# A change to a kernel

A Trainium2 kernel in Tile. Each change is traced through the code before it is run; then its result is given, and at the end why.

## The inputs

From the reference program:

~~~python
D_MODEL = 1024
BATCH = 1
SEQ = 512
DEPTH = 1
MEM_LEN = 256
MOBA_HEADS = 8
MOBA_HEAD_DIM = 64
MOBA_BLOCK = 256
MOBA_TOPK = 3
FOX_HEADS = 8
FOX_HEAD_DIM = 64
MEM_HEADS = 4
MEM_HEAD_DIM = 128
Q_BLOCK = 128
ROPE_THETA = 500000.0
ROPE_FRACTION_DIV = 4
N_BRANCHES = 3
D_FF = ((-((-8 * D_MODEL) // 3)) + 255) // 256 * 256
NORM_EPS = 1e-6
MOBA_WIDTH = MOBA_HEADS * MOBA_HEAD_DIM
FOX_WIDTH = FOX_HEADS * FOX_HEAD_DIM
MEM_WIDTH = MEM_HEADS * MEM_HEAD_DIM
IN_SIZES = (MOBA_WIDTH,) * 3 + (FOX_WIDTH,) * 3 + (FOX_HEADS, MEM_WIDTH) + (D_MODEL,) * N_BRANCHES
D_IN = sum(IN_SIZES)
kernel_name = "hybrid_moba_fox_memory_layer"
_drawn_inputs = setup_inputs
def setup_inputs(seed: int = 0) -> dict:
    key = jax.random.key(seed)
    ks = jax.random.split(key, 24)
    L = DEPTH
    def normal(k, shape, scale):
        return jax.random.normal(k, shape, jnp.float32) * scale
    def gain(k, shape):
        return 1.0 + 0.1 * jax.random.normal(k, shape, jnp.float32)
    return {
        "x": normal(ks[0], (BATCH, SEQ, D_MODEL), 1.0),
        "mem": normal(ks[1], (BATCH, MEM_LEN, D_MODEL), 1.0),
        "g_mix": gain(ks[2], (L, D_MODEL)),
        "w_in": normal(ks[3], (L, D_MODEL, D_IN), D_MODEL ** -0.5),
        "b_forget": 4.0 + 0.5 * jax.random.normal(ks[4], (L, FOX_HEADS), jnp.float32),
        "g_q_moba": gain(ks[5], (L, MOBA_HEAD_DIM)),
        "g_k_moba": gain(ks[6], (L, MOBA_HEAD_DIM)),
        "g_q_fox": gain(ks[7], (L, FOX_HEAD_DIM)),
        "g_k_fox": gain(ks[8], (L, FOX_HEAD_DIM)),
        "g_q_mem": gain(ks[9], (L, MEM_HEAD_DIM)),
        "g_k_mem": gain(ks[10], (L, MEM_HEAD_DIM)),
        "g_mem": gain(ks[11], (L, D_MODEL)),
        "w_mem_kv": normal(ks[12], (L, D_MODEL, 2 * MEM_WIDTH), D_MODEL ** -0.5),
        "w_br_moba": normal(ks[13], (L, MOBA_WIDTH, D_MODEL), MOBA_WIDTH ** -0.5),
        "w_br_fox": normal(ks[14], (L, FOX_WIDTH, D_MODEL), FOX_WIDTH ** -0.5),
        "w_br_mem": normal(ks[15], (L, MEM_WIDTH, D_MODEL), MEM_WIDTH ** -0.5),
        "w_out": normal(ks[16], (L, D_MODEL, D_MODEL), D_MODEL ** -0.5),
        "g_ffn": gain(ks[17], (L, D_MODEL)),
        "w_gate": normal(ks[18], (L, D_MODEL, D_FF), D_MODEL ** -0.5),
        "w_up": normal(ks[19], (L, D_MODEL, D_FF), D_MODEL ** -0.5),
        "w_down": normal(ks[20], (L, D_FF, D_MODEL), D_FF ** -0.5),
    }
def setup_inputs(seed=0):
    import zlib
    import numpy as np
    out = dict(_drawn_inputs(seed))
    spreads = {}
    factors = {'g_q_moba': 5.983,
     'g_k_moba': 5.891,
     'g_q_fox': 4.584,
     'g_k_fox': 4.977,
     'g_q_mem': 8.0,
     'g_k_mem': 8.0,
     'g_mem': 6.234}
    for name, (base, spread) in spreads.items():
        noise = np.random.default_rng([zlib.crc32(name.encode()), seed]).standard_normal(out[name].shape)
        drawn = base * np.exp(spread * noise) if base else spread * noise
        out[name] = jnp.asarray(drawn.astype(out[name].dtype))
    for name, factor in factors.items():
        out[name] = (out[name] * factor).astype(out[name].dtype)
    return out
~~~

## The kernel

This version passes the check below.

~~~python
from collections import deque
from contextlib import ExitStack
import numpy as np
import concourse.bass as bass
import concourse.tile as tile
from concourse import mybir
from concourse._compat import with_exitstack
from concourse.masks import make_identity
F32 = mybir.dt.float32
F32R = mybir.dt.float32r
AF = mybir.ActivationFunctionType
OP = mybir.AluOpType
AX = mybir.AxisListType
P = 128
S = 512
NT = S // P
M = 256
MT = M // P
D = 1024
KD = D // P
DFF = 2816
KF = DFF // P
EPS = 1e-6
BIG = 1e30
SLOT = 1056
NSLOT = 47
Q_M, K_M, V_M, Q_F, K_F, V_F, Q_C, A_M, A_F, A_C = (
    0, 512, 1024, 1536, 2048, 2560, 3080, 3592, 4616, 5640)
PASSES = ((0, 0), (0, 1), (1, 0))
def f32(ap):
    return ap.bitcast(F32)
@with_exitstack
def hybrid_layer(ctx, tc, rope, x, mem, g_mix, w_in, b_forget, g_q_moba, g_k_moba, g_q_fox,
                 g_k_fox, g_q_mem, g_k_mem, g_mem, w_mem_kv, w_br_moba, w_br_fox, w_br_mem,
                 w_out, g_ffn, w_gate, w_up, w_down, out):
    nc = tc.nc
    act, dve, pool, pe = nc.scalar, nc.vector, nc.gpsimd, nc.tensor
    consts = ctx.enter_context(tc.tile_pool(name="consts", bufs=1))
    U = ctx.enter_context(tc.tile_pool(name="u", bufs=1))
    small = ctx.enter_context(tc.tile_pool(name="small", bufs=6))
    psum = ctx.enter_context(tc.tile_pool(name="psum", bufs=1, space=bass.MemoryType.PSUM))
    dram = ctx.enter_context(tc.tile_pool(name="dram", bufs=1, space=bass.MemoryType.DRAM))
    ctx.enter_context(tc.manual_schedule())
    def slot(name, dt=F32):
        return U.tile([P, SLOT], dt, name=name, tag="u", bufs=NSLOT)
    table = [None]
    def use_table(name):
        if table[0] != name:
            act.preload_act_table_set(name)
            table[0] = name
    halves = {}
    def half_slot(name):
        t = halves.pop(name, None)
        if t is not None:
            return t[:, 512:1024]
        halves[name] = t = slot(name)
        return t[:, :512]
    BANKS = {"m": 3, "a": 5}
    def bank(tag):
        return psum.tile([P, 512], F32, name="ps_" + tag, tag=tag, bufs=BANKS[tag])
    def sm(name, w, bufs=6):
        return small.tile([P, w], F32, name=name, tag=name, bufs=bufs)
    def dsrc(t, offset, pattern):
        return bass.AP(tensor=t.tensor, offset=t.offset + offset, ap=pattern)
    pieces = []
    def plan_cols(w, rows, ncols, col, width):
        for k in range(0, rows // P, 4):
            pieces.append((dsrc(w, k * P * ncols + col, [[ncols, P], [P * ncols, 4], [1, width]]),
                           4, width))
    DIN = w_in.shape[2]
    for c in (0, 256):
        plan_cols(w_mem_kv, D, 1024, c, 256)
    for c in (512, 768):
        plan_cols(w_mem_kv, D, 1024, c, 256)
    for c in (0, 256):
        plan_cols(w_in, D, DIN, Q_C + c, 256)
    def plan_gates(a, wb, chunks):
        for c in chunks:
            plan_cols(w_in, D, DIN, a + 256 * c, 256)
            plan_cols(wb, 512, D, 256 * c, 256)
    for b in (Q_M, K_M, V_M):
        plan_cols(w_in, D, DIN, b, 256)
    plan_gates(A_C, w_br_mem, (0, 1))
    for b in (Q_M, K_M, V_M):
        plan_cols(w_in, D, DIN, b + 256, 256)
    plan_gates(A_C, w_br_mem, (2, 3))
    plan_cols(w_in, D, DIN, V_F + 256, 264)
    plan_cols(w_in, D, DIN, Q_F + 256, 256)
    plan_cols(w_in, D, DIN, K_F + 256, 256)
    plan_gates(A_M, w_br_moba, (0, 1))
    for b in (Q_F, K_F, V_F):
        plan_cols(w_in, D, DIN, b, 256)
    plan_gates(A_M, w_br_moba, (2, 3))
    plan_gates(A_F, w_br_fox, (0, 1, 2, 3))
    for c in range(0, D, 256):
        plan_cols(w_out, D, D, c, 256)
    for c in range(0, DFF, 256):
        plan_cols(w_gate, D, DFF, c, 256)
        plan_cols(w_up, D, DFF, c, 256)
    for k in range(KF):
        pieces.append((dsrc(w_down, k * P * D, [[D, P], [1, D]]), 1, D))
    raws, split = {}, {}
    st = {"load": 0, "split": 0, "take": 0}
    RAW_AHEAD = 3
    def load_next():
        i = st["load"]
        if i >= len(pieces):
            return
        src, nk, w = pieces[i]
        r = slot("w_raw")
        dst = r[:, :nk * w] if nk == 1 else r[:, :nk * w].rearrange("p (k c) -> p k c", k=nk)
        nc.sync.dma_start(dst, src)
        raws[i] = r
        st["load"] += 1
    def split_next():
        i = st["split"]
        if i >= len(pieces):
            return
        _, nk, w = pieces[i]
        n = nk * w
        if i not in split:
            split[i] = slot("w_hi", F32R), slot("w_lo", F32R)
            c = slice(0, n // 2)
        else:
            c = slice(n // 2, n)
        r, (hi, lo) = raws[i], split[i]
        act.activation(hi[:, c], r[:, c], AF.Copy)
        pend.append(lambda: dve.tensor_tensor(lo[:, c], r[:, c], f32(hi[:, c]), op=OP.subtract))
        if c.start:
            run_pend()
            raws.pop(i)
            split[i] = tuple(t[:, :n].rearrange("p (k c) -> p k c", k=nk) for t in (hi, lo))
            st["split"] += 1
            load_next()
    def take(n):
        while st["split"] < st["take"] + n:
            split_next()
        run_pend()
        got = [split.pop(st["take"] + j) for j in range(n)]
        st["take"] += n
        return got
    side = deque()
    deferred = []
    pace = {"credit": 0.0, "ns": 0, "n": 0}
    QUANTUM = 1300
    AHEAD = 2
    pend = []
    def run_pend():
        for fn in pend:
            fn()
        pend.clear()
    def run_due():
        due = [d for d in deferred if d[0] <= 1]
        deferred[:] = [[d[0] - 1, d[1]] for d in deferred if d[0] > 1]
        for d in due:
            d[1]()
    def tick():
        if st["split"] < st["take"] + AHEAD:
            split_next()
        run_due()
        if side:
            pace["credit"] += side[0][0]
            while pace["credit"] >= 1 and side:
                pace["credit"] -= 1
                side.popleft()[1]()
        if not side:
            pace["credit"] = 0.0
        run_pend()
    def mm(ps, lhsT, rhs, n, start, stop):
        if pace["ns"] >= QUANTUM:
            pace["ns"] = 0
            tick()
        pe.matmul(ps, lhsT, rhs, start=start, stop=stop)
        pace["ns"] += n * 0.42
    def flush_side():
        while side:
            side.popleft()[1]()
            run_due()
            run_pend()
        for _ in range(2):
            run_due()
            run_pend()
    def beside(steps, rate):
        side.extend((rate, fn) for fn in steps)
    def later(n, fn):
        deferred.append([n, fn])
    def evac_split(hi, lo, src, scale=None, late=False):
        if scale is None:
            act.activation(hi, src, AF.Copy)
            def low():
                dve.tensor_tensor(lo, src, f32(hi), op=OP.subtract)
        else:
            act.activation(hi, src, AF.Copy, scale=scale)
            def low():
                dve.scalar_tensor_tensor(lo, src, scale, f32(hi), op0=OP.mult, op1=OP.subtract)
        if late:
            pend.append(low)
        else:
            low()
    def rsqrt(ss, inv_n, w, delay=0, rows=None, nh=1):
        v, y0, a, r = sm("rv", 16), sm("ry", 16), sm("ra", 16), sm("rr", 16)
        v, y0, a, r = v[:, :w], y0[:, :w], a[:, :w], r[:, :w]
        def by_rows(o, i):
            o3, i3 = (q.rearrange("p (t h) -> p t h", h=nh) for q in (o, i))
            dve.tensor_tensor(o3, i3, rows[:, :, None].to_broadcast([P, w // nh, nh]), op=OP.mult)
        def estimate():
            if rows is not None:
                by_rows(ss, ss)
                by_rows(ss, ss)
            dve.tensor_scalar(v, ss, inv_n, EPS, op0=OP.mult, op1=OP.add)
            use_table("natural_log_exp_and_others")
            act.activation(a, v, AF.Ln)
            act.activation(y0, a, AF.Exp, scale=-0.5)
        def newton():
            dve.tensor_tensor(a, y0, y0, op=OP.mult)
            dve.scalar_tensor_tensor(a, a, -0.5, v, op0=OP.mult, op1=OP.mult)
            dve.scalar_tensor_tensor(r, a, 1.5, y0, op0=OP.add, op1=OP.mult)
            if rows is not None:
                by_rows(r, r)
        if delay:
            later(delay, estimate)
            later(delay + 1, newton)
        else:
            estimate()
            newton()
        return r
    use_table("natural_log_exp_and_others")
    grow_mem = consts.tile([8, P], F32, name="grow_mem")
    nc.scalar.dma_start(grow_mem, g_mem.rearrange("o (k p) -> (o k) p", p=P))
    mem_h, x_t = [], []
    def load_mem(half):
        r = slot("mem_h")
        v = r[:, :1024].rearrange("p (t d) -> p t d", t=MT)
        nc.sync.dma_start(v, mem[0, :, half * 512:(half + 1) * 512].rearrange("(t p) d -> p t d", p=P))
        mem_h.append(v)
    def load_x():
        r = slot("x_t")
        t = len(x_t)
        nc.sync.dma_start(r[:, :D], x[0, t * P:(t + 1) * P, :])
        x_t.append(r)
    load_mem(0)
    load_next()
    load_mem(1)
    for _ in range(3):
        load_next()
    load_x()
    ident = consts.tile([P, P], F32, name="ident")
    make_identity(nc, ident)
    NG = 22
    GMIX, GFFN, GQF, GQM, GQC, GKF, GKM, GKC = 0, 8, 16, 17, 18, 19, 20, 21
    grow = consts.tile([NG, P], F32, name="grow")
    nc.sync.dma_start(grow[0:8], g_mix.rearrange("o (k p) -> (o k) p", p=P))
    nc.sync.dma_start(grow[8:16], g_ffn.rearrange("o (k p) -> (o k) p", p=P))
    for r, g in ((GQF, g_q_fox), (GQM, g_q_moba), (GKF, g_k_fox), (GKM, g_k_moba)):
        nc.sync.dma_start(grow[r:r + 1].rearrange("o (a d) -> o a d", a=2),
                            dsrc(g, 0, [[64, 1], [0, 2], [1, 64]]))
    nc.sync.dma_start(grow[GQC:GQC + 1], g_q_mem)
    nc.sync.dma_start(grow[GKC:GKC + 1], g_k_mem)
    load_x()
    rope_t = consts.tile([P, NT, 32], F32, name="rope_t")
    nc.gpsimd.dma_start(rope_t, rope)
    grot = consts.tile([P, 2, 16], F32, name="grot")
    nc.gpsimd.dma_start(grot[:, 0], dsrc(g_q_moba, 0, [[0, P], [1, 16]]))
    nc.gpsimd.dma_start(grot[:, 1], dsrc(g_k_moba, 0, [[0, P], [1, 16]]))
    bfor = consts.tile([P, 8], F32, name="bfor")
    nc.gpsimd.dma_start(bfor, dsrc(b_forget, 0, [[0, P], [1, 8]]))
    mz = consts.tile([P, 512], F32, name="mz")
    pool.memset(mz, 0.0)
    pool.affine_select(mz[:, 384:512], mz[:, 384:512], pattern=[[-1, P]], compare_op=OP.is_ge,
                       fill=BIG, base=0, channel_multiplier=1)
    gcol_mem = consts.tile([P, 8], F32, name="gcol_mem")
    gcol = consts.tile([P, NG], F32, name="gcol")
    cg = consts.tile([P, 2, NT, 16], F32, name="cg")
    sg = consts.tile([P, 2, NT, 16], F32, name="sg")
    tp = bank("a")
    pe.transpose(tp[:, :8], grow_mem, ident[:8, :8])
    dve.tensor_copy(gcol_mem, tp[:, :8])
    mhT = []
    def turn_mem(half):
        banks = [bank("a"), bank("a")]
        mslots = [slot("mhT", F32R) for _ in range(2)]
        for b in range(2):
            for kk in range(2):
                for t in range(MT):
                    k = 2 * b + kk
                    pe.transpose(banks[b][:, kk * 256 + t * P:kk * 256 + (t + 1) * P],
                                 mem_h[half][:, t, k * P:(k + 1) * P], ident)
        for kk in range(2):
            for b in range(2):
                k = 4 * half + 2 * b + kk
                hi, lo = (mslots[b][:, kk * 512 + o:kk * 512 + o + 256] for o in (0, 256))
                evac_split(hi, lo, banks[b][:, kk * 256:(kk + 1) * 256], gcol_mem[:, k:k + 1])
        for b in range(2):
            for kk in range(2):
                mhT.append(tuple(mslots[b][:, kk * 512 + o:kk * 512 + o + 256] for o in (0, 256)))
    ssp, ssm = sm("ssp", 4, 1), sm("ssm", 2, 1)
    def mem_square(t, half):
        act.activation(half_slot("sqm"), mem_h[half][:, t, :], AF.Square,
                       accum_out=ssp[:, 2 * t + half:2 * t + half + 1])
    def small_gains():
        tg = bank("a")
        pe.transpose(tg[:, :NG], grow, ident[:NG, :NG])
        dve.tensor_copy(gcol, tg[:, :NG])
        for a in (0, 64):
            dve.memset(gcol[a:a + 16, GQM:GQM + 1], 1.0)
            dve.memset(gcol[a:a + 16, GKM:GKM + 1], 1.0)
        dve.tensor_scalar(gcol[:, GQF:GQM + 1], gcol[:, GQF:GQM + 1], -(64.0 ** -0.5), None, op0=OP.mult)
        dve.tensor_scalar(gcol[:, GQC:GQC + 1], gcol[:, GQC:GQC + 1], -(128.0 ** -0.5), None, op0=OP.mult)
        for j in range(2):
            g = grot[:, j:j + 1, :].to_broadcast([P, NT, 16])
            pool.tensor_tensor(cg[:, j], rope_t[:, :, 0:16], g, op=OP.mult)
            for a in (0, 8):
                g8 = grot[:, j:j + 1, 8 - a:16 - a].to_broadcast([P, NT, 8])
                pool.tensor_tensor(sg[:, j, :, a:a + 8], rope_t[:, :, 16 + a:24 + a], g8, op=OP.mult)
    def tok_group(lhs, t, W, n, tag="m"):
        ps = bank(tag)
        nk = len(lhs)
        for k in range(nk):
            for a, b in PASSES:
                mm(ps[:, :n], lhs[k][a][:, t * P:(t + 1) * P], W[k // 4][b][:, k % 4, :n], n,
                   (k == 0 and (a, b) == PASSES[0]), (k == nk - 1 and (a, b) == PASSES[-1]))
        return ps
    def mem_groups():
        ps = [bank("m"), bank("m")]
        for half in range(2):
            W = take(1)[0]
            for t in range(MT):
                for k in range(4 * half, 4 * half + 4):
                    for a, b in PASSES:
                        mm(ps[t][:, :256], mhT[k][a][:, t * P:(t + 1) * P], W[b][:, k % 4, :], 256,
                           (k == 0 and (a, b) == PASSES[0]), (k == KD - 1 and (a, b) == PASSES[-1]))
        return ps
    def head_chunk(lhs, ntok, d, kind, gc, dst, blk0, lag=8, pre=None, rows=None):
        if lhs is not None:
            W = take(2)
        nh = 256 // d
        raw = slot("raw")
        ss = sm("ss", 16, 4)
        for t in range(ntok):
            ps = tok_group(lhs, t, W, 256) if lhs is not None else pre[t]
            r = raw[:, t * 256:(t + 1) * 256]
            act.activation(r, ps[:, :256], AF.Copy)
            sq = small.tile([P, 256], F32, name="sq", tag="sq", bufs=2)
            act.activation(sq, r, AF.Square)
            pend.append(lambda t=t, sq=sq: dve.tensor_reduce(
                ss[:, t * nh:(t + 1) * nh], sq.rearrange("p (h d) -> p h d", h=nh),
                axis=AX.X, op=OP.add))
            if t == ntok - 1:
                w = ntok * nh
                e = 2 if rows is None else 4
                rs = rsqrt(ss[:, :w], 1.0 / d, w, e, rows=rows, nh=nh)
                def norm(t0, t1):
                    n = (t1 - t0) * nh
                    r3 = raw[:, t0 * 256:t1 * 256].rearrange("p (g d) -> p g d", d=d)
                    pool.tensor_tensor(r3, r3, rs[:, t0 * nh:t1 * nh, None].to_broadcast([P, n, d]),
                                       op=OP.mult)
                def rotate():
                    j = 0 if gc == GQM else 1
                    r4 = raw[:, :ntok * 256].rearrange("p (t h d) -> p t h d", t=ntok, h=nh)
                    tmp = small.tile([P, ntok, nh, 16], F32, name="rtmp", tag="rtmp", bufs=2)
                    for a in (0, 8):
                        pool.tensor_tensor(
                            tmp[:, :, :, a:a + 8], r4[:, :, :, 8 - a:16 - a],
                            sg[:, j, :, None, a:a + 8].to_broadcast([P, ntok, nh, 8]), op=OP.mult)
                    pool.tensor_tensor(r4[:, :, :, :16], r4[:, :, :, :16],
                                       cg[:, j, :, None, :].to_broadcast([P, ntok, nh, 16]), op=OP.mult)
                    pool.tensor_tensor(r4[:, :, :, :16], r4[:, :, :, :16], tmp, op=OP.add)
                later(e + 2, lambda: norm(0, 2))
                if ntok == NT:
                    later(e + 3, lambda: norm(2, 4))
                if kind == "rope":
                    later(e + 4, rotate)
                def turn_pair(blk):
                    tb = bank("a")
                    for tt in range(ntok):
                        pe.transpose(tb[:, tt * P:(tt + 1) * P],
                                     raw[:, tt * 256 + blk * P:tt * 256 + (blk + 1) * P], ident)
                    g = gcol[:, gc:gc + 1]
                    if gc in (GQM, GQF):
                        o = slot("qT", F32R)
                        dst[blk0 + blk] = o
                        o2 = [(o[:, 0:512], o[:, 0:512]), (o[:, 512:1024], o[:, 512:1024])]
                    else:
                        ks = [slot("kT", F32R), slot("kT", F32R)]
                        dst[blk0 + blk] = ks
                        o2 = [(k[:, 0:512], k[:, 512:1024]) for k in ks]
                    for h, (hi, lo) in enumerate(o2):
                        r = slice(64 * h, 64 * h + 64)
                        act.activation(hi[r], tb[r], AF.Copy, scale=g[r])
                    for h, (hi, lo) in enumerate(o2):
                        r = slice(64 * h, 64 * h + 64)
                        q = slice(64 - 64 * h, 128 - 64 * h)
                        dve.scalar_tensor_tensor(lo[q if gc in (GQM, GQF) else r], tb[r], g[r],
                                                 f32(hi[r]), op0=OP.mult, op1=OP.subtract)
                    if gc not in (GQM, GQF):
                        def double():
                            nc.gpsimd.dma_start(ks[0][64:128, :1024], ks[0][0:64, :1024])
                            nc.gpsimd.dma_start(ks[1][0:64, :1024], ks[1][64:128, :1024])
                        later(1, double)
                def turn(blk):
                    if d == 64:
                        return turn_pair(blk)
                    tb = bank("a")
                    w = ntok * P
                    for tt in range(ntok):
                        pe.transpose(tb[:, tt * P:(tt + 1) * P],
                                     raw[:, tt * 256 + blk * P:tt * 256 + (blk + 1) * P], ident)
                    o = slot("qkT", F32R)
                    evac_split(o[:, :w], o[:, w:2 * w], tb[:, :w], gcol[:, gc:gc + 1])
                    dst[blk0 + blk] = (o[:, :w], o[:, w:2 * w])
                later(lag, lambda: turn(0))
                later(lag + 1, lambda: turn(1))
    QC, KC, VC = {}, {}, {}
    QM, KM, VM = {}, {}, {}
    QF, KF_, VF = {}, {}, {}
    hT = []
    ssx = sm("ssx", NT, 1)
    def square_x(t):
        act.activation(slot("junk")[:, :D], x_t[t][:, :D], AF.Square, accum_out=ssx[:, t:t + 1])
    def scale_x(t):
        r = rsx[t // 2][:, t % 2:t % 2 + 1]
        pool.tensor_scalar(x_t[t][:, :D], x_t[t][:, :D], r, 1.0, op0=OP.mult, op1=OP.mult)
    rsx = {}
    def rms_x(half):
        rsx[half] = rsqrt(ssx[:, 2 * half:2 * half + 2], 1.0 / D, 2, 1)
        later(3, lambda: scale_x(2 * half))
        later(3, lambda: scale_x(2 * half + 1))
    def turn_x(k):
        tb = bank("a")
        for t in range(NT):
            pe.transpose(tb[:, t * P:(t + 1) * P], x_t[t][:, k * P:(k + 1) * P], ident)
        o = slot("hT", F32R)
        evac_split(o[:, :512], o[:, 512:1024], tb, gcol[:, GMIX + k:GMIX + k + 1])
        hT.append((o[:, :512], o[:, 512:1024]))
    def idle():
        pass
    rs_mem = sm("rsm", MT, 1)
    def rms_mem():
        dve.tensor_reduce(ssm, ssp.rearrange("p (t a) -> p t a", a=2), axis=AX.X, op=OP.add)
        r = rsqrt(ssm, 1.0 / D, 2)
        dve.tensor_copy(rs_mem, r)
    beside([lambda: mem_square(0, 0), lambda: mem_square(1, 0), lambda: mem_square(0, 1),
            lambda: mem_square(1, 1), rms_mem, lambda: square_x(0), lambda: square_x(1),
            lambda: rms_x(0), small_gains, lambda: square_x(2), lambda: square_x(3),
            lambda: rms_x(1), idle, idle, idle]
           + [lambda k=k: turn_x(k) for k in range(KD)], 1.0)
    split_next()
    split_next()
    turn_mem(0)
    turn_mem(1)
    for c in range(2):
        pre = mem_groups()
        if c == 0:
            load_x()
            load_x()
        head_chunk(None, MT, 128, "plain", GKC, KC, 2 * c, lag=8, pre=pre, rows=rs_mem)
    vslots = [slot("memv", F32R) for _ in range(MT)]
    for c in range(2):
        pre = mem_groups()
        for t in range(MT):
            ps = pre[t]
            hi, lo = (vslots[t][:, o + c * 256:o + (c + 1) * 256] for o in (0, 512))
            evac_split(hi, lo, ps[:, :256], rs_mem[:, t:t + 1])
    flush_side()
    for c in range(2):
        head_chunk(hT, NT, 128, "plain", GQC, QC, 2 * c)
    YC, YM, YF = {}, {}, {}
    def mem_attention():
        state = {}
        def scores(h, u):
            ps = bank("a")
            for i2 in range(2):
                i = 2 * u + i2
                for a, b in PASSES:
                    pe.matmul(ps[:, i2 * 256:(i2 + 1) * 256], QC[h][a][:, i * P:(i + 1) * P],
                              KC[h][b], start=(a, b) == PASSES[0], stop=(a, b) == PASSES[-1])
            state["s", h, u] = ps
        def softmax(h, u):
            ps = state.pop(("s", h, u))
            pt = half_slot("p_t")
            mn, sume, rc = sm("mn", 2), sm("se", 2), sm("rc", 2)
            dve.tensor_reduce(mn, ps.rearrange("p (a b) -> p a b", a=2), axis=AX.X, op=OP.min)
            state["p", h, u] = pt, ps, mn, sume, rc
        def exps(h, u):
            pt, ps, mn, sume, rc = state["p", h, u]
            for i2 in range(2):
                act.activation(pt[:, i2 * 256:(i2 + 1) * 256], ps[:, i2 * 256:(i2 + 1) * 256], AF.Exp,
                               scale=-1.0, bias=mn[:, i2:i2 + 1], accum_out=sume[:, i2:i2 + 1])
            def scale():
                dve.reciprocal(rc, sume)
                for i2 in range(2):
                    c = slice(i2 * 256, (i2 + 1) * 256)
                    pool.tensor_scalar(pt[:, c], pt[:, c], rc[:, i2:i2 + 1], 1.0, op0=OP.mult,
                                       op1=OP.mult)
            later(1, scale)
        def turn(h, u):
            if u == 0:
                state["t", h] = slot("memph", F32R), slot("mempl", F32R)
            pt = state.pop(("p", h, u))[0]
            tb = bank("a")
            for j in range(2):
                for i2 in range(2):
                    pe.transpose(tb[:, j * 256 + i2 * P:j * 256 + (i2 + 1) * P],
                                 pt[:, i2 * 256 + j * P:i2 * 256 + (j + 1) * P], ident)
            hi, lo = (t[:, :1024].rearrange("p (j q) -> p j q", j=2)[:, :, u * 256:(u + 1) * 256]
                      for t in state["t", h])
            evac_split(hi, lo, tb.rearrange("p (j q) -> p j q", j=2), late=True)
        def values(h):
            PT = state.pop(("t", h))
            yb = bank("a")
            for j in range(2):
                for a, b in PASSES:
                    pe.matmul(yb, vslots[j][:, a * 512 + h * P:a * 512 + (h + 1) * P],
                              PT[b][:, j * 512:(j + 1) * 512],
                              start=(j == 0 and (a, b) == PASSES[0]),
                              stop=(j == 1 and (a, b) == PASSES[-1]))
            o = slot("yT", F32R)
            evac_split(o[:, :512], o[:, 512:1024], yb, late=True)
            YC[h] = (o[:, :512], o[:, 512:1024])
        units = [(h, u) for h in range(4) for u in range(2)]
        steps = []
        for n in range(len(units) + 4):
            def step(n=n):
                if n < len(units):
                    scores(*units[n])
                    softmax(*units[n])
                if 0 <= n - 4 < len(units) and units[n - 4][1] == 1:
                    values(units[n - 4][0])
                if 0 <= n - 2 < len(units):
                    turn(*units[n - 2])
                if n < len(units):
                    exps(*units[n])
            steps.append(step)
        return steps
    def attention(pairs, Q, K, V, Y, bias):
        state = {}
        def scores(p, s, i):
            nk = (i + 1) * P
            n = max(256, nk)
            ps = bank("a")
            for b in range(2):
                pe.matmul(ps[:, :n], Q[p][:, s * 512 + i * P:s * 512 + (i + 1) * P],
                          K[p][s][:, b * 512:b * 512 + n], start=b == 0, stop=b == 1)
            state["s", p, s, i] = ps
        def softmax(p, s, i):
            nk = (i + 1) * P
            ps = state.pop(("s", p, s, i))
            pt = half_slot("p_t")
            mn, sume, rc = sm("mn", 2), sm("se", 2), sm("rc", 2)
            mn, sume, rc = mn[:, :1], sume[:, :1], rc[:, :1]
            if bias is None:
                dve.tensor_tensor_reduce(pt[:, :nk], ps[:, :nk], mz[:, 384 - i * P:512], op0=OP.add,
                                         op1=OP.min, scale=1.0, scalar=3e38, accum_out=mn)
            else:
                cb = bias[2 * p + s]
                first = 3e38
                if i:
                    m0 = sm("m0", 1)
                    dve.tensor_tensor_reduce(pt[:, :i * P], ps[:, :i * P], cb[:, :i * P], op0=OP.add,
                                             op1=OP.min, scale=1.0, scalar=3e38, accum_out=m0)
                    first = m0
                dve.tensor_tensor_reduce(pt[:, i * P:nk], ps[:, i * P:nk],
                                         cb[:, 512 + i * P:512 + nk], op0=OP.add, op1=OP.min,
                                         scale=1.0, scalar=first, accum_out=mn)
            state["p", p, s, i] = pt, mn, sume, rc
        def exps(p, s, i):
            nk = (i + 1) * P
            pt, mn, sume, rc = state["p", p, s, i]
            act.activation(pt[:, :nk], pt[:, :nk], AF.Exp, scale=-1.0, bias=mn, accum_out=sume)
            def scale():
                dve.reciprocal(rc, sume)
                pool.tensor_scalar(pt[:, :nk], pt[:, :nk], rc, 1.0, op0=OP.mult, op1=OP.mult)
            later(1, scale)
        def turn(p, s, i):
            half = i // 2
            if i % 2 == 0:
                if half == 0:
                    t = slot("pt0", F32R)[:, :1024].rearrange("p (a j q) -> p a j q", a=2, j=2)
                    state["t", p, s, half] = t[:, 0], t[:, 1]
                else:
                    state["t", p, s, half] = tuple(
                        slot("pt1", F32R)[:, :1024].rearrange("p (j q) -> p j q", j=4)
                        for _ in range(2))
                for t in state["t", p, s, half]:
                    pool.memset(f32(t[:, i + 1, 0:P]), 0.0)
            pt = state.pop(("p", p, s, i))[0]
            tb = bank("a")
            for j in range(i + 1):
                pe.transpose(tb[:, j * P:(j + 1) * P], pt[:, j * P:(j + 1) * P], ident)
            o = (i % 2) * P
            hi, lo = (t[:, :i + 1, o:o + P] for t in state["t", p, s, half])
            evac_split(hi, lo, tb[:, :(i + 1) * P].rearrange("p (j q) -> p j q", q=P), late=True)
        def values(p, s, half):
            PT = state.pop(("t", p, s, half))
            nj = 2 * half + 2
            yb = bank("a")
            for j in range(nj):
                for b in range(2):
                    pe.matmul(yb[:, :256], V[p][:, j, 2 * s:2 * s + 2, :], PT[b][:, j, :],
                              start=(j == 0 and b == 0), stop=(j == nj - 1 and b == 1))
            if (s, half) == (0, 0):
                state["y", p] = half_slot("y32")
            y32 = state["y", p]
            own, oth = slice(64 * s, 64 * s + 64), slice(64 - 64 * s, 128 - 64 * s)
            c = slice(half * 256, half * 256 + 256)
            act.activation(y32[own, c], yb[oth, :256], AF.Copy)
            pend.append(lambda: dve.tensor_tensor(y32[own, c], yb[own, :256], y32[own, c], op=OP.add))
            if (s, half) == (1, 1):
                def finish():
                    o = slot("yT", F32R)
                    evac_split(o[:, :512], o[:, 512:1024], y32, late=True)
                    Y[p] = (o[:, :512], o[:, 512:1024])
                later(1, finish)
                state.pop(("y", p))
        units = [(p, s, 2 * half + e) for p in pairs for half in range(2) for s in range(2)
                 for e in range(2)]
        LAG = 4
        steps = []
        for n in range(len(units) + LAG + 2):
            def step(n=n):
                if n < len(units):
                    scores(*units[n])
                    softmax(*units[n])
                m = n - LAG - 2
                if 0 <= m < len(units) and units[m][2] % 2 == 1:
                    p, s, i = units[m]
                    values(p, s, i // 2)
                m += 2
                if 0 <= m < len(units):
                    turn(*units[m])
                if n < len(units):
                    exps(*units[n])
            steps.append(step)
        return steps
    def v_chunk(V, pairs, n=256, extra=None):
        W = take(2)
        for p in pairs:
            V[p] = slot("v", F32R)[:, :1024].rearrange("p (j s d) -> p j s d", j=4, s=4)
        for t in range(NT):
            ps = tok_group(hT, t, W, n)
            for a, p in enumerate(pairs):
                src = ps[:, a * P:(a + 1) * P].rearrange("p (s d) -> p s d", s=2)
                evac_split(V[p][:, t, 0:4:3, :], V[p][:, t, 1:3, :], src, late=True)
            if extra is not None:
                extra(t, ps)
    acc, mg = {}, {}
    def feat_group(W, f, rhs, ps, c0=0, n=512):
        nk = len(rhs)
        for k in range(nk):
            for a, b in PASSES:
                mm(ps[:, c0:c0 + n], W[k // 4][a][:, k % 4, f * P:(f + 1) * P],
                   rhs[k][b][:, c0:c0 + n], n,
                   (k == 0 and (a, b) == PASSES[0]), (k == nk - 1 and (a, b) == PASSES[-1]))
    def gate_chunk(bi, Y, jc):
        if bi == 0:
            acc[jc] = slot("acc")
        W = take(2)
        th = slot("th")
        for f in range(2):
            ps = bank("m")
            feat_group(W, f, hT, ps)
            use_table("exp_and_others")
            act.activation(th[:, f * 512:(f + 1) * 512], ps, AF.Tanh, scale=0.5)
        W = take(1)
        if any(p not in Y for p in range(4)):
            flush_side()
        rhs = [Y[p] for p in range(4)]
        for f in range(2):
            ps = bank("m")
            feat_group(W, f, rhs, ps)
            t = th[:, f * 512:(f + 1) * 512]
            a = acc[jc][:, f * 512:(f + 1) * 512]
            if bi == 0:
                dve.scalar_tensor_tensor(a, t, 1.0, ps, op0=OP.add, op1=OP.mult)
                continue
            dve.scalar_tensor_tensor(t, t, 1.0, ps, op0=OP.add, op1=OP.mult)
            if bi == 1:
                pool.tensor_tensor(a, a, t, op=OP.add)
                continue
            dve.tensor_tensor(a, a, t, op=OP.add)
            o = slot("mg", F32R)
            hi, lo = o[:, :512], o[:, 512:1024]
            act.activation(hi, a, AF.Copy, scale=0.5)
            dve.scalar_tensor_tensor(lo, a, 0.5, f32(hi), op0=OP.mult, op1=OP.subtract)
            mg[2 * jc + f] = (hi, lo)
    head_chunk(hT, NT, 64, "rope", GQM, QM, 0)
    beside(mem_attention(), 0.75)
    head_chunk(hT, NT, 64, "rope", GKM, KM, 0)
    v_chunk(VM, (0, 1))
    later(2, lambda: beside(attention((0, 1), QM, KM, VM, YM, None), 0.5))
    for jc in (0, 1):
        gate_chunk(0, YC, jc)
    head_chunk(hT, NT, 64, "rope", GQM, QM, 2)
    head_chunk(hT, NT, 64, "rope", GKM, KM, 2)
    v_chunk(VM, (2, 3))
    later(2, lambda: beside(attention((2, 3), QM, KM, VM, YM, None), 0.5))
    for jc in (2, 3):
        gate_chunk(0, YC, jc)
    z = consts.tile([P, NT, 8], F32, name="z")
    bias = {}
    def forget(t, ps):
        dve.tensor_tensor(z[:, t, :], ps[:, 256:264], bfor, op=OP.add)
        if t == NT - 1:
            w = NT * 8
            zf = z.rearrange("p t h -> p (t h)")
            a, e, s, q, r = (small.tile([P, w], F32, name="lf" + str(j), tag="lf" + str(j), bufs=1)
                             for j in range(5))
            def f1():
                act.activation(a, zf, AF.Abs)
                act.activation(e, a, AF.Exp, scale=-1.0)
            def f2():
                dve.tensor_scalar(a, e, 2.0, None, op0=OP.add)
                dve.reciprocal(s, a)
                dve.tensor_tensor(s, s, e, op=OP.mult)
                dve.tensor_tensor(q, s, s, op=OP.mult)
                dve.tensor_scalar(r, q, 1.0 / 17, 1.0 / 15, op0=OP.mult, op1=OP.add)
            def f3(ns):
                for n in ns:
                    dve.tensor_tensor(r, r, q, op=OP.mult)
                    dve.tensor_scalar(r, r, 1.0 / n, None, op0=OP.add)
            def f4():
                dve.scalar_tensor_tensor(r, r, 2.0, s, op0=OP.mult, op1=OP.mult)
                dve.scalar_tensor_tensor(r, zf, 0.0, r, op0=OP.min, op1=OP.subtract)
            def cum():
                tb = bank("a")
                for tt in range(NT):
                    pe.transpose(tb[:8, tt * P:(tt + 1) * P], r[:, tt * 8:(tt + 1) * 8], ident)
                c = slot("cum")
                dve.memset(c[:8, 512:1024], 0.0)
                dve.tensor_tensor_scan(c[:8, 0:512], tb[:8, :], c[:8, 512:1024], initial=0.0,
                                       op0=OP.add, op1=OP.add)
                cd = dram.tile([8, 512], F32, name="cum_d")
                nc.scalar.dma_start(cd, c[:8, 0:512])
                state_c.append(cd)
            later(1, f1)
            later(2, f2)
            for j, n in enumerate((13, 11, 9, 7, 5, 3, 1)):
                later(3 + j, lambda n=n: f3((n,)))
            later(10, f4)
            later(12, cum)
    state_c = []
    def load_bias(h):
        b = bias[h] = slot("ckb")
        nc.scalar.dma_start(b[:, :512], state_c[0][h:h + 1, :].to_broadcast([P, 512]))
    def mask_bias(h):
        b = bias[h]
        pool.tensor_tensor(b[:, 512:1024].rearrange("p (a k) -> p a k", a=4),
                           b[:, :512].rearrange("p (a k) -> p a k", a=4),
                           mz[:, None, 384:512].to_broadcast([P, 4, P]), op=OP.add)
    v_chunk(VF, (2, 3), 264, forget)
    head_chunk(hT, NT, 64, "plain", GQF, QF, 2)
    head_chunk(hT, NT, 64, "plain", GKF, KF_, 2)
    for h in (4, 5, 6, 7):
        load_bias(h)
    for h in (4, 5, 6, 7):
        later(h, lambda h=h: mask_bias(h))
    later(10, lambda: beside(attention((2, 3), QF, KF_, VF, YF, bias), 0.65))
    for jc in (0, 1):
        gate_chunk(1, YM, jc)
    head_chunk(hT, NT, 64, "plain", GQF, QF, 0)
    head_chunk(hT, NT, 64, "plain", GKF, KF_, 0)
    for h in (0, 1, 2, 3):
        load_bias(h)
    v_chunk(VF, (0, 1))
    for h in (0, 1, 2, 3):
        later(h + 1, lambda h=h: mask_bias(h))
    later(2, lambda: beside(attention((0, 1), QF, KF_, VF, YF, bias), 0.85))
    for jc in (2, 3):
        gate_chunk(1, YM, jc)
    for jc in range(4):
        gate_chunk(2, YF, jc)
    use_table("natural_log_exp_and_others")
    mgl = [mg[j] for j in range(KD)]
    x1 = []
    for t in range(NT):
        r = slot("x1")
        nc.sync.dma_start(r[:, :D], x[0, t * P:(t + 1) * P, :])
        x1.append(r)
    ss2 = consts.tile([P, NT, 4], F32, name="ss2")
    def out_group(t, c, W):
        ps = tok_group(mgl, t, W, 256)
        xs = x1[t][:, c * 256:(c + 1) * 256]
        dve.tensor_tensor(xs, ps[:, :256], xs, op=OP.add)
        sq = small.tile([P, 256], F32, name="sq", tag="sq", bufs=2)
        act.activation(sq, xs, AF.Square, accum_out=ss2[:, t, c:c + 1])
    for c in range(2):
        W = take(2)
        for t in range(NT):
            out_group(t, c, W)
    W2, W3 = take(2), take(2)
    h2 = {}
    h2T = []
    def norm2(t):
        s1 = sm("s1", 1, 4)
        dve.tensor_reduce(s1, ss2[:, t, :], axis=AX.X, op=OP.add)
        r = rsqrt(s1, 1.0 / D, 1)
        h2[t] = slot("h2")
        dve.tensor_scalar(h2[t][:, :D], x1[t][:, :D], r, None, op0=OP.mult)
    def turn2(u):
        for b4, tag in enumerate("aaaa"):
            tb = bank(tag)
            for k2 in range(2):
                k = 2 * b4 + k2
                for t2 in range(2):
                    o = k2 * 256 + t2 * P
                    pe.transpose(tb[:, o:o + P], h2[2 * u + t2][:, k * P:(k + 1) * P], ident)
            for k2 in range(2):
                k = 2 * b4 + k2
                if u == 0:
                    o = slot("h2T", F32R)
                    h2T.append((o[:, :512], o[:, 512:1024]))
                hi, lo = (a[:, u * 256:(u + 1) * 256] for a in h2T[k])
                evac_split(hi, lo, tb[:, k2 * 256:(k2 + 1) * 256], gcol[:, GFFN + k:GFFN + k + 1])
    for t in range(NT):
        out_group(t, 2, W2)
        out_group(t, 3, W3)
        norm2(t)
        if t == 2:
            turn2(0)
    use_table("silu_and_others")
    gT = []
    def glu(sl, ps_g):
        act.activation(sl, ps_g, AF.Silu)
    def glu_end(sl, ps_u):
        dve.tensor_tensor(sl, sl, ps_u, op=OP.mult)
        o = slot("gT", F32R)
        evac_split(o[:, :512], o[:, 512:1024], sl)
        gT.append((o[:, :512], o[:, 512:1024]))
    Wg, Wu = take(2), take(2)
    ps4 = [bank("m"), bank("m"), bank("m"), bank("a")]
    for half in range(2):
        for n, (W, f) in enumerate(((Wg, 0), (Wg, 1), (Wu, 0), (Wu, 1))):
            feat_group(W, f, h2T, ps4[n], half * 256, 256)
            if half == 0 and n == 1:
                turn2(1)
    sl = slot("silu")
    for f in range(2):
        glu(sl[:, f * 512:(f + 1) * 512], ps4[f])
    for f in range(2):
        glu_end(sl[:, f * 512:(f + 1) * 512], ps4[2 + f])
    for c in range(1, DFF // 256):
        Wg = take(2)
        sl = slot("silu")
        for f in range(2):
            ps = bank("m")
            feat_group(Wg, f, h2T, ps)
            glu(sl[:, f * 512:(f + 1) * 512], ps)
        Wu = take(2)
        for f in range(2):
            ps = bank("m")
            feat_group(Wu, f, h2T, ps)
            glu_end(sl[:, f * 512:(f + 1) * 512], ps)
    accs = [bank(tag) for tag in "aaaaammm"]
    TAIL = 6
    def down(t, n, k, W):
        ps = accs[2 * t + n]
        for a, b in PASSES:
            mm(ps, gT[k][a][:, t * P:(t + 1) * P], W[b][:, 0, n * 512:(n + 1) * 512], 512,
               (k == 0 and (a, b) == PASSES[0]), (k == KF - 1 and (a, b) == PASSES[-1]))
    for k in range(KF - TAIL):
        W = take(1)[0]
        for t in range(NT):
            for n in range(2):
                down(t, n, k, W)
    Ws = take(TAIL)
    for t in range(NT):
        for n in range(2):
            for j in range(TAIL):
                down(t, n, KF - TAIL + j, Ws[j])
            o = slot("o")
            dve.tensor_tensor(o[:, :512], accs[2 * t + n], x1[t][:, n * 512:(n + 1) * 512], op=OP.add)
            nc.sync.dma_start(out[0, t * P:(t + 1) * P, n * 512:(n + 1) * 512], o[:, :512])
def rope_table():
    half, rot = 8, 16
    inv = (np.float32(1.0) / (np.float32(500000.0) ** (
        np.arange(half, dtype=np.float32) * np.float32(2.0) / np.float32(rot)))).astype(np.float32)
    ang = np.arange(S, dtype=np.float32)[:, None] * inv[None, :]
    cos, sin = np.cos(ang), np.sin(ang)
    t = np.concatenate([cos, cos, -sin, sin], axis=1).astype(np.float32)
    return np.ascontiguousarray(t.reshape(NT, P, 32).transpose(1, 0, 2))
_INS = ['x', 'mem', 'g_mix', 'w_in', 'b_forget', 'g_q_moba', 'g_k_moba', 'g_q_fox', 'g_k_fox',
        'g_q_mem', 'g_k_mem', 'g_mem', 'w_mem_kv', 'w_br_moba', 'w_br_fox', 'w_br_mem', 'w_out',
        'g_ffn', 'w_gate', 'w_up', 'w_down']
_OUTS = [((1, 512, 1024), 'float32')]
def kernel(**inputs):
    import concourse.bacc as _bacc
    from concourse.bass_utils import run_bass_kernel_spmd as _run
    nc = _bacc.Bacc("TRN2", target_bir_lowering=False, num_devices=1)
    arrays, args = {}, []
    rope = rope_table()
    arrays["const_rope"] = rope
    args.append(nc.dram_tensor("const_rope", rope.shape, F32, kind="ExternalInput").ap())
    for name in _INS:
        a = np.ascontiguousarray(inputs[name])
        arrays[f"in_{name}_dram"] = a
        args.append(nc.dram_tensor(f"in_{name}_dram", a.shape, mybir.dt.from_np(a.dtype),
                                   kind="ExternalInput").ap())
    for i, (shape, dtype) in enumerate(_OUTS):
        dt = mybir.dt.from_np(np.dtype(dtype))
        args.append(nc.dram_tensor(f"out_{i}_dram", shape, dt, kind="ExternalOutput").ap())
    with tile.TileContext(nc) as tc:
        hybrid_layer(tc, *args)
    r = _run(nc, [arrays], core_ids=[0])
    return r.results[0]["out_0_dram"]
~~~

## The check

Each version is built for the chip and then run in the instruction-level simulator with its race detector on. The run must end, and the outputs must be finite and agree with the reference within bounds. A version can fail by a data race, a semaphore race, a deadlock, NaN or inf, wrong values, a read of memory that it has not written, or a refusal by the build. The simulator fills memory that was never written with NaN and refuses most reads of bytes that still belong to an earlier tile. Tile gives a tile its slot at its first write; tiles of one tag take their slots in the order in which the code first writes them, while other ready work may be reordered; a deadlock over slots is found when the kernel is built.

## Change 1, to the kernel above

~~~diff
--- before.py
+++ after.py
@@ -197,17 +197,19 @@
             pend.append(low)
         else:
             low()
-    def rsqrt(ss, inv_n, w, delay=0, rows=None, nh=1):
+    def rsqrt(ss, inv_n, w, delay=None, rows=None, nh=1, out=None):
         v, y0, a, r = sm("rv", 16), sm("ry", 16), sm("ra", 16), sm("rr", 16)
-        v, y0, a, r = v[:, :w], y0[:, :w], a[:, :w], r[:, :w]
+        v, y0, a = v[:, :w], y0[:, :w], a[:, :w]
+        r = r[:, :w] if out is None else out
         def by_rows(o, i):
             o3, i3 = (q.rearrange("p (t h) -> p t h", h=nh) for q in (o, i))
             dve.tensor_tensor(o3, i3, rows[:, :, None].to_broadcast([P, w // nh, nh]), op=OP.mult)
-        def estimate():
+        def variance():
             if rows is not None:
                 by_rows(ss, ss)
                 by_rows(ss, ss)
             dve.tensor_scalar(v, ss, inv_n, EPS, op0=OP.mult, op1=OP.add)
+        def estimate():
             use_table("natural_log_exp_and_others")
             act.activation(a, v, AF.Ln)
             act.activation(y0, a, AF.Exp, scale=-0.5)
@@ -217,12 +219,11 @@
             dve.scalar_tensor_tensor(r, a, 1.5, y0, op0=OP.add, op1=OP.mult)
             if rows is not None:
                 by_rows(r, r)
-        if delay:
-            later(delay, estimate)
-            later(delay + 1, newton)
-        else:
-            estimate()
-            newton()
+        for n, stage in enumerate((variance, estimate, newton)):
+            if delay is None:
+                stage()
+            else:
+                later(delay + n, stage)
         return r
     use_table("natural_log_exp_and_others")
     grow_mem = consts.tile([8, P], F32, name="grow_mem")
@@ -330,7 +331,7 @@
                         mm(ps[t][:, :256], mhT[k][a][:, t * P:(t + 1) * P], W[b][:, k % 4, :], 256,
                            (k == 0 and (a, b) == PASSES[0]), (k == KD - 1 and (a, b) == PASSES[-1]))
         return ps
-    def head_chunk(lhs, ntok, d, kind, gc, dst, blk0, lag=8, pre=None, rows=None):
+    def head_chunk(lhs, ntok, d, kind, gc, dst, blk0, lag=9, pre=None, rows=None):
         if lhs is not None:
             W = take(2)
         nh = 256 // d
@@ -347,7 +348,7 @@
                 axis=AX.X, op=OP.add))
             if t == ntok - 1:
                 w = ntok * nh
-                e = 2 if rows is None else 4
+                e = 2 if rows is None else 6
                 rs = rsqrt(ss[:, :w], 1.0 / d, w, e, rows=rows, nh=nh)
                 def norm(t0, t1):
                     n = (t1 - t0) * nh
@@ -365,11 +366,11 @@
                     pool.tensor_tensor(r4[:, :, :, :16], r4[:, :, :, :16],
                                        cg[:, j, :, None, :].to_broadcast([P, ntok, nh, 16]), op=OP.mult)
                     pool.tensor_tensor(r4[:, :, :, :16], r4[:, :, :, :16], tmp, op=OP.add)
-                later(e + 2, lambda: norm(0, 2))
+                later(e + 3, lambda: norm(0, 2))
                 if ntok == NT:
-                    later(e + 3, lambda: norm(2, 4))
+                    later(e + 4, lambda: norm(2, 4))
                 if kind == "rope":
-                    later(e + 4, rotate)
+                    later(e + 5, rotate)
                 def turn_pair(blk):
                     tb = bank("a")
                     for tt in range(ntok):
@@ -423,8 +424,8 @@
     rsx = {}
     def rms_x(half):
         rsx[half] = rsqrt(ssx[:, 2 * half:2 * half + 2], 1.0 / D, 2, 1)
-        later(3, lambda: scale_x(2 * half))
-        later(3, lambda: scale_x(2 * half + 1))
+        later(4, lambda: scale_x(2 * half))
+        later(4, lambda: scale_x(2 * half + 1))
     def turn_x(k):
         tb = bank("a")
         for t in range(NT):
@@ -437,12 +438,11 @@
     rs_mem = sm("rsm", MT, 1)
     def rms_mem():
         dve.tensor_reduce(ssm, ssp.rearrange("p (t a) -> p t a", a=2), axis=AX.X, op=OP.add)
-        r = rsqrt(ssm, 1.0 / D, 2)
-        dve.tensor_copy(rs_mem, r)
+        rsqrt(ssm, 1.0 / D, 2, 1, out=rs_mem)
     beside([lambda: mem_square(0, 0), lambda: mem_square(1, 0), lambda: mem_square(0, 1),
             lambda: mem_square(1, 1), rms_mem, lambda: square_x(0), lambda: square_x(1),
             lambda: rms_x(0), small_gains, lambda: square_x(2), lambda: square_x(3),
-            lambda: rms_x(1), idle, idle, idle]
+            lambda: rms_x(1), idle, idle, idle, idle]
            + [lambda k=k: turn_x(k) for k in range(KD)], 1.0)
     split_next()
     split_next()
@@ -453,7 +453,7 @@
         if c == 0:
             load_x()
             load_x()
-        head_chunk(None, MT, 128, "plain", GKC, KC, 2 * c, lag=8, pre=pre, rows=rs_mem)
+        head_chunk(None, MT, 128, "plain", GKC, KC, 2 * c, lag=11, pre=pre, rows=rs_mem)
     vslots = [slot("memv", F32R) for _ in range(MT)]
     for c in range(2):
         pre = mem_groups()
~~~

### Trace

1. The hunks in order.
- `rsqrt`: `delay=None` default, new `out`, a new first stage `variance` (DVE) split from `estimate` (ACT), and the stages queued at `delay+0/1/2`. Tags rv, ry, ra, rr.
- `head_chunk` default `lag` 8 to 9. `e` with rows 4 to 6. `norm` at e+3 and e+4, `rotate` at e+5.
- `rms_x`: both `scale_x` at 4 instead of 3.
- `rms_mem`: `rsqrt(ssm, 1.0 / D, 2, 1, out=rs_mem)`, now deferred, replaces the immediate call and copy.
- One more `idle`. The mem K chunk's `lag` goes 8 to 11.

2. Clock. `mm` ticks once `pace["ns"] >= 1300`. At n=256 each matmul adds 107.52, so 12 give 1290 and 13 give 1398: the ticks fall before matmuls 14, 27, 40 and so on, and N matmuls give (N-1)//13 ticks. Inside a tick `run_due` comes before the side step, and `later(n)` queued in tick T runs in tick T+n. One `mem_groups` is 48 matmuls, so the ticks after each of the four are 3, 7, 11 and 14.

3. Is `rs_mem` written before each read? `rms_mem` is side step 5, rate 1.0, tick 5. Variance runs at 6, estimate at 7, newton at 8, which writes `rs_mem` through `r`. First reader: mem chunk 0, queued at tick 3 with e=6, whose variance with `by_rows` runs at 9. Chunk 1 is queued at 7, variance at 13. The V evacuation `rs_mem[:, t:t + 1]` first runs after the third group, past tick 11. All follow tick 8. With the old e=4 the first read would be at 7, which is why 6 is needed.

4. Is `out` legal? `rs_mem` is [P, 2] F32 SBUF, w=2, and newton writes it by a DVE `scalar_tensor_tensor`, rows None. The "rr" tile made in that call is never written or read; a tile takes its slot at first write, so it takes none.

5. Mem chunk stages. Chunk 0: variance 9, estimate 10, newton 11, norm 12 (e+3=9), turns 14 and 15. `ss` is complete, because the pended reduces run at the next `take`. `gcol` comes from `small_gains`, step 9, before turn 14. Chunk 1: variance 13, estimate 14, newton 15, norm 16, turns 18 and 19. `flush_side` starts after tick 14 with 24-14=10 side steps left, so its calls of `run_due` are numbers 15 to 26, and both turns are inside it.

6. x path. `rms_x(0)` at 8: stages 9, 10, 11, scale 12. `rms_x(1)` at 12: 13, 14, 15, scale 16. In the flush a side step precedes the due work of its own number. `turn_x(0)` is step 12+4+1=17, after due 16. With three idles it would be step 16 and would read `x_t[2]` before its scale; the added `idle` closes this.

7. Ordinary chunks, e=2: variance +2, estimate +3, newton +4, norms +5 and +6, rotate +7, turns +9 and +10. The transposes follow every write of `raw`.

8. QC for `mem_attention`. After 288, 384 and 480 matmuls the ticks are 22, 29 and 36. QC[0] turns at 31 and QC[2] at 38. The side is queued at 36 at 0.75: step 1 at 38, step 5 (head 2) at 43. Closed.

9. Does a later K turn meet the first `scores`? `scores` reads all 128 partitions of `K[p][s]`, half of which `double` writes one tick after the turn. KM ends at 576 matmuls, tick 44: turn(0) 53, double 54. V ends at 672, tick 51, so attention is appended at 53. `mem_attention` used 12 steps by 52 and credit was zeroed, giving 0.5 at 53 and the first `scores` at 54. `run_due` at 54 issues `double` first. It holds, with no tick to spare.

10. Second moba pair. Leftover ns 967.68. 144 gate matmuls at 215.04 tick at 3, 10, ..., 143: 21 ticks, to 72. Leftover 430.08, so the 256-wide ticks come at 10, 23 and on: Q ends at 79, K at 87, V at 94. turn(0) 96, double 97, attention appended at 96. The earlier attention runs step k at 52+2k, so its last (22nd) step uses tick 96's credit. New first `scores` at 98. Could the new side run in 96 itself? No, credit is 0 after that pop.

11. Fox (2,3). Gates reach 114 with ns 1505. VF at n=264 reaches 122, Q 130, K 137. turn(0) 146, double and `later(10)` both 147, in due work before any side step; the first step is at 148. The YM check comes at tick 144; YM's last values are at 140 and its finish at 141, so no flush intervenes.

12. Fox (0,1). Gates to 158, Q 165, K 173, V 180. turn(0) 182, double 183, attention appended at 182. The earlier one takes 34 ticks from 146, to 180, so the side is empty and credit is 0.85 at 182; step 1 at 183, after `double` in due. `mask_bias(0)` is at 181. Each chunk's turn(1) serves the pair's second member, read only from unit 8 on.

13. Slots. `raw` lives one tick longer, three for mem. In the attention phases turn(1) still precedes the first side step in code order, so the raw slot's last read comes before the first `p_t` write. In the mem phase the sum is about 4 x_t, 2 mem_h, 4 raw weights, 8 splits, 4 mhT, 2 raw, 2 memv, 8 hT and a few qkT, under 47. Tags rv, ry, ra, rr have six buffers; at most two or three calls overlap (9 to 11: chunk 0 and x half 0; 13 to 15: chunk 1 and x half 1). The "a" banks used in due turns are evacuated in the same call.

14. Tables. `estimate` calls `use_table` before Ln. `gate_chunk` calls it again before each Tanh, with no tick in between. The Trainium skill (ScalarE activation LUTs) lists exp in both `exp_and_others` and `natural_log_exp_and_others`, so an attention Exp is right after either. `norm2` passes no delay, so its three stages run at once before `r` is read; no caller passes 0.

15. DVE reading another DVE result through `v`, `a` and `rs_mem` is a tracked tile dependence, so its semaphore is generated; splitting off `variance` adds no hidden state.

16. Weighing. Every retimed producer still precedes its reader. The riskiest access is the first `scores` on K in the same tick as `double` (54 and 183), closed by `run_due()` standing before the side loop in `tick`; next is `rs_mem` at tick 9 against its write at 8. Slot pressure, summed only roughly, is the remaining risk. The forecast is a pass.

Verdict before the run: it passes the check (chance of passing: 91 in 100).

### Result

The version passed the check.

## Why change 1 passed

A near version read memory that it had not written, or went out of bounds:

~~~text
RuntimeError: Attempt to read data for sbuf tensor rsm_126 (id: 28) accessed memory that's uninitialized
~~~

From that version to this one:

~~~diff
--- before.py
+++ after.py
@@ -198,7 +198,8 @@
         else:
             low()
-    def rsqrt(ss, inv_n, w, delay=None, rows=None, nh=1):
+    def rsqrt(ss, inv_n, w, delay=None, rows=None, nh=1, out=None):
         v, y0, a, r = sm("rv", 16), sm("ry", 16), sm("ra", 16), sm("rr", 16)
-        v, y0, a, r = v[:, :w], y0[:, :w], a[:, :w], r[:, :w]
+        v, y0, a = v[:, :w], y0[:, :w], a[:, :w]
+        r = r[:, :w] if out is None else out
         def by_rows(o, i):
             o3, i3 = (q.rearrange("p (t h) -> p t h", h=nh) for q in (o, i))
@@ -348,5 +349,5 @@
             if t == ntok - 1:
                 w = ntok * nh
-                e = 2 if rows is None else 5
+                e = 2 if rows is None else 6
                 rs = rsqrt(ss[:, :w], 1.0 / d, w, e, rows=rows, nh=nh)
                 def norm(t0, t1):
@@ -438,6 +439,5 @@
     def rms_mem():
         dve.tensor_reduce(ssm, ssp.rearrange("p (t a) -> p t a", a=2), axis=AX.X, op=OP.add)
-        r = rsqrt(ssm, 1.0 / D, 2, 1)
-        later(4, lambda: dve.tensor_copy(rs_mem, r))
+        rsqrt(ssm, 1.0 / D, 2, 1, out=rs_mem)
     beside([lambda: mem_square(0, 0), lambda: mem_square(1, 0), lambda: mem_square(0, 1),
             lambda: mem_square(1, 1), rms_mem, lambda: square_x(0), lambda: square_x(1),
@@ -454,5 +454,5 @@
             load_x()
             load_x()
-        head_chunk(None, MT, 128, "plain", GKC, KC, 2 * c, lag=10, pre=pre, rows=rs_mem)
+        head_chunk(None, MT, 128, "plain", GKC, KC, 2 * c, lag=11, pre=pre, rows=rs_mem)
     vslots = [slot("memv", F32R) for _ in range(MT)]
     for c in range(2):
~~~

It holds because `rs_mem` is written one tick before its first reader. `rms_mem` is the fifth side step. With `rsqrt(ssm, 1.0 / D, 2, 1, out=rs_mem)` its stages run at ticks 6, 7 and 8, and `newton` writes `rs_mem` at 8. The first mem K chunk is queued after tick 3. With `e = 2 if rows is None else 6` its `variance`, which reads `rs_mem` in `by_rows`, runs at tick 9.

The near version had 5 there, so that read fell at tick 8, while `later(4, lambda: dve.tensor_copy(rs_mem, r))` wrote at tick 9. Code order thus put the read before any write. The message names `rsm_126` as uninitialized, and only `sm("rsm", MT, 1)` has that name.

By the code, 6 alone would not do with that copy (not run): both would fall at tick 9, and the reader was queued first. `run_due` keeps list order, so with 6 the copy must also go, as here, or run a tick earlier. The rule comes from the code and the message: Tile orders accesses as traced and cannot supply a producer that is traced later.

Another tight place is `double` at ticks 54 and 183, in the tick of the first `scores` on that K; `run_due()` stands before the side loop in `tick`.

On a chip. No chip run of this version is shown, and a pass in the simulator leaves that open.

The trace in hindsight. The forecast was right. Step 3 decided it: write at tick 8, first read at tick 9; a recount from 48 matmuls per `mem_groups` gives the same.

Step 13 is false in "In the attention phases turn(1) still precedes the first side step in code order". `mem_attention` takes its first step at tick 38, while the second QC chunk's turn(1) runs at 39 and the first QM chunk's at 46. Those raw slots are live beside `p_t`.

The slot total there was only rough; the pass settles that the build found no deadlock over slots.

To carry over. When a producer is deferred through a tick queue, recount the tick of its write and of the first read. For equal ticks within that queue, check which was queued first, since the list order decides which is traced first.
